# A change to a kernel

A Trainium2 kernel in raw Bass. Each change is traced through the code before it is run; then its result is given, and at the end why.

## The inputs

From the reference program:

~~~python
D_MODEL = 1024
BATCH = 1
SEQ = 256
DEPTH = 1
N_MEM = 256
EPS = 1e-6
FOX_HEADS = 8
FOX_HEAD_DIM = 64
FOX_WIDTH = FOX_HEADS * FOX_HEAD_DIM
Q_BLOCK = 128
GDN_HEADS = 4
GDN_HEAD_DIM = 128
GDN_WIDTH = GDN_HEADS * GDN_HEAD_DIM
CONV_WIDTH = 4
CHUNK = 64
MIX_WIDTH = FOX_WIDTH + GDN_WIDTH
IN_PROJ_SIZES = (FOX_WIDTH, FOX_WIDTH, FOX_WIDTH, FOX_HEADS,
                 GDN_WIDTH, GDN_WIDTH, GDN_WIDTH, GDN_WIDTH, GDN_HEADS, GDN_HEADS)
IN_PROJ_WIDTH = sum(IN_PROJ_SIZES)
SPLIT_POINTS = tuple(np.cumsum(IN_PROJ_SIZES)[:-1].tolist())
MEM_HEADS = 4
MEM_HEAD_DIM = D_MODEL // MEM_HEADS
D_FF = 2816
FFN_RESIDUAL_WEIGHT = 0.5
CONV_WIDTH_2 = D_MODEL
CONV_TAPS = 31
DIFF_HEADS = 8
DIFF_HEAD_DIM = 64
DIFF_V_DIM = 2 * DIFF_HEAD_DIM
QK_WIDTH = DIFF_HEADS * 2 * DIFF_HEAD_DIM
ATTN_WIDTH = DIFF_HEADS * DIFF_V_DIM
ROPE_THETA = 500000.0
ROPE_DIM = DIFF_HEAD_DIM // 4
IN_SIZES = (CONV_WIDTH_2, CONV_WIDTH_2, QK_WIDTH, QK_WIDTH, ATTN_WIDTH, D_MODEL, D_MODEL)
def setup_inputs(seed=0):
    out = dict(first_inputs(seed))
    for name, value in second_inputs(seed + 1).items():
        if name != "x":
            out[name + "_2"] = value
    return out
def setup_inputs(seed=0):
    import zlib
    import numpy as np
    out = dict(_drawn_inputs(seed))
    spreads = {}
    factors = {'ffn1_post_norm': 3.338,
     'gdn_out_norm': 3.304,
     'mix_post_norm': 2.901,
     'mem_pre_norm': 3.858,
     'mem_kv_norm': 2.733,
     'mem_post_norm': 3.343,
     'ffn2_pre_norm': 4.346,
     'ffn2_post_norm': 6.842,
     'norm1_g_2': 6.874,
     'conv_dw_b_2': 64.0,
     'conv_ln_g_2': 43.695,
     'conv_ln_b_2': 64.0,
     'b_pw2_2': 64.0,
     'q_norm_g_2': 8.0,
     'k_norm_g_2': 8.0,
     'lambda_q1_2': 64.0,
     'lambda_k1_2': 64.0,
     'lambda_q2_2': 8.0,
     'lambda_k2_2': 8.0,
     'subln_g_2': 39.775,
     'norm2_g_2': 6.784,
     'router_bias_2': 8.0}
    for name, (base, spread) in spreads.items():
        noise = np.random.default_rng([zlib.crc32(name.encode()), seed]).standard_normal(out[name].shape)
        drawn = base * np.exp(spread * noise) if base else spread * noise
        out[name] = __import__('jax').numpy.asarray(drawn.astype(out[name].dtype))
    for name, factor in factors.items():
        out[name] = (out[name] * factor).astype(out[name].dtype)
    return out
~~~

## The kernel

This version passes the check below. Parts that the changes do not touch are left out, as marked.

~~~python
from contextlib import ExitStack
import math
import numpy as np
import concourse.bass as bass
from concourse import mybir
F32 = mybir.dt.float32
F32R = mybir.dt.float32r
I32 = mybir.dt.int32
ALU = mybir.AluOpType
ACT = mybir.ActivationFunctionType
AX = mybir.AxisListType
P = 128
D = 1024
DC = D // P
S = 256
T = S // P
EPS = 1e-6
D_FF = 2816
FB = 256
NF = D_FF // FB
N_EXP = 64
NS = 4
SLOT = DC * 512 + 2 * D
# ... lines 24 to 28 left out
ARENA = 16448
class Steps:
    def __init__(self, eng, own):
        self.eng, self.own, self.count = eng, own, {}
    def __call__(self, ins, sem=None):
        sem = self.own if sem is None else sem
# ... lines 35 to 39 left out
        self.eng, self.full, self.free, self.n = eng, full, free, 0
# ... lines 41 to 52 left out
class Banks:
    def __init__(self, eng, full, free, banks):
        self.eng, self.full, self.free, self.banks, self.n = eng, full, free, banks, 0
    def fill(self):
        if self.n >= len(self.banks):
            self.eng.wait_ge(self.free, self.n - len(self.banks) + 1)
        self.n += 1
        return self.banks[(self.n - 1) % len(self.banks)]
    def take(self):
        self.n += 1
        self.eng.wait_ge(self.full, self.n)
        return self.banks[(self.n - 1) % len(self.banks)]
# ... lines 65 to 79 left out
def program(nc, A, out, ctx):
# ... lines 81 to 90 left out
    h = sb("h", [P, T, D])
    xn = sb("xn", [P, T, D])
# ... lines 93 to 101 left out
    earlier = sb("earlier", [P, 8, 8])
    eps = sb("eps", [P, 1])
    eps4 = sb("eps4", [P, 1])
    stat = sb("stat", [P, 32])
    sm = sb("sm", [P, 528])
    gainb = [sb(f"gainb{i}", [P, D]) for i in range(2)]
    preg = sb("preg", [P, 5, DC])
    arena = sb("arena", [P, ARENA])
    ps = [ctx.enter_context(nc.psum_tensor(f"bank{i}", [P, 512], F32)) for i in range(8)]
    hybrid_gates = nc.dram_tensor("hybrid_gates", [2, P, T, D], F32).ap()
    def view(t, start, shape):
        v = t[:, start:start + int(np.prod(shape))]
        names = "abcd"[:len(shape)]
        if len(shape) > 1:
            v = v.rearrange(f"p ({' '.join(names)}) -> p {' '.join(names)}",
                            **{k: s for k, s in zip(names, shape)})
        return v
    def carve(start, *shape):
        end = start + int(np.prod(shape))
        assert end <= ARENA, (start, shape)
        return view(arena, start, shape), end
    def every(ap, *shape):
        for _ in shape:
# ... lines 125 to 131 left out
    v_step, a_step, g_step = sem("vector_step"), sem("scalar_step"), sem("gpsimd_step")
# ... lines 133 to 139 left out
    mod_full, mod_free = sem("mod_parts_full"), sem("mod_parts_set")
    MOD_BANKS = (4, 5, 6, 7)
    release = []
    handed = []
    passed = []
    class Pe:
        def __init__(self, eng):
# ... lines 147 to 152 stand in the diff
            self.eng.wait_ge(loaded[b % NS], 16 * LOADS * (b // NS + 1))
            return b % NS
        def get(self):
            self.sets += 1
# ... lines 157 to 160 left out
        def released(self):
            release.append((psum_full, self.q.n))
    class Vec:
# ... lines 164 to 169 left out
        def ask(self):
            self.eng.sem_inc(scalar_in, 1)
        def answer(self):
            self.outs += 1
            self.eng.wait_ge(scalar_out, self.outs)
        def hand(self):
            b = self.q.take()
            handed.append((b, self.q.n))
            return b
        def pass_on(self, n):
            for _ in range(n):
                self.q.n += 1
                passed.append(((self.q.n - 1) % 8, self.q.n))
# ... lines 183 to 196 left out
    class Act:
        def __init__(self, eng):
            self.eng, self.do = eng, Steps(eng, a_step)
            self.mods = Banks(eng, mod_full, mod_free, MOD_BANKS)
# ... lines 201 to 205 left out
        def put(self):
            self.eng.sem_inc(scalar_out, 1)
# ... lines 208 to 214 left out
        def bank(self):
            self.hands += 1
            return ps[handed[self.hands - 1][0]]
        def hand(self):
            self.hands += 1
            return handed[self.hands - 1]
        def full(self, hand):
            self.eng.wait_ge(psum_full, hand[1])
            return ps[hand[0]]
        def root_table(self):
            self.do(self.eng.activation(stat[:, 30:31], eps[:], ACT.Sqrt))
    def act_norm(a, src):
        for t in range(T):
# ... lines 228 to 230 left out
            a.do(a.eng.activation(xn[:, t], src[:, t], ACT.Square, accum_out=stat[:, t:t + 1]))
            a.do(a.eng.activation(stat[:, 2 + t:3 + t], stat[:, t:t + 1], ACT.Sqrt, bias=eps[:],
                                  scale=1.0 / D))
            a.put()
        while a.between:
            a.between.pop(0)()
    def vec_norm_tile(v, src, t):
        v.answer()
        v.do(v.eng.reciprocal(stat[:, 4 + t:5 + t], stat[:, 2 + t:3 + t]))
        v.do(v.eng.tensor_scalar(xn[:, t], src[:, t], stat[:, 4 + t:5 + t], None, ALU.mult))
    def vec_norm(v, src):
        for t in range(T):
            vec_norm_tile(v, src, t)
            v.feed()
    BY_TILE = ((0, 0), (0, 1), (1, 0), (1, 1))
    BY_HALF = ((0, 0), (1, 0), (0, 1), (1, 1))
    def act_bank_norm(a, bank, weight, order):
        part = {1.0: eps, 0.5: eps4}[weight]
        scale = 1.0 / (D * weight * weight)
# ... lines 250 to 255 stand in the diff
            else:
# ... lines 257 to 275 stand in the diff
            b = v.q.take()
            if gain is None:
                v.do(v.eng.tensor_copy(dst[:, c:c + 2, :], view(ps[b], 0, (2, S))), psum_free)
            else:
                for k in range(2):
# ... lines 281 to 285 left out
    def vec_to_features_shared(v, dst, chunks, gain=None, shift=None):
        for c in range(0, chunks, 2):
# ... lines 288 to 291 left out
            if gain is None:
                ins = v.eng.tensor_copy(dst[:, c:c + 2, :], view(ps[b], 0, (2, S)))
            else:
                for k in range(2):
                    one = slice(c + k, c + k + 1)
                    more = (None, ALU.mult) if shift is None else \
# ... lines 298 to 303 left out
    def act_to_features(a, dst, chunks, gain=None, shift=None):
        for c in range(2, chunks, 4):
            b = a.take()
            if gain is None:
                a.eng.activation(dst[:, c:c + 2, :], view(ps[b], 0, (2, S)), ACT.Copy)\
                 .then_inc(psum_free, 1)
            else:
                for k in range(2):
                    one = slice(c + k, c + k + 1)
                    how, more = (ACT.Copy, {}) if shift is None else \
# ... lines 314 to 316 left out
                ins.then_inc(psum_free, 1)
    def pe_tiles_to_features(pe, src, chunks):
        banks = [pe.q.fill() for _ in range(0, chunks, 2)]
        full = pe.q.n
# ... lines 321 to 330 stand in the diff
            for k in range(2):
                for t in range(T):
                    ins = pe.eng.transpose(ps[b][:, k * S + t * P:k * S + (t + 1) * P],
                                           src(c + k, t), ident[:])
# ... lines 335 to 338 left out
    def pe_tokens(pe, lhs, n=512, bias=None):
        w = wide[pe.slot()]
        for t in range(T):
            b = pe.q.fill()
            for c in range(DC):
                ins = pe.eng.matmul(ps[b][:, 0:n], lhs[:, c, t * P:(t + 1) * P], w[:, c, 0:n],
                                    start=c == 0, stop=c == DC - 1 and bias is None)
            if bias is not None:
# ... lines 347 to 356 left out
                                        w[:, c, (f + k) * P:(f + k + 1) * P], rhs[:, c, :],
                                        start=c == 0, stop=c == DC - 1)
            ins.then_inc(psum_full, 1)
        pe.released()
# ... lines 361 to 373 stand in the diff
        a.root_table()
        act_bank_norm(a, lambda t, n: a.full(got[2 * n + t]), 1.0, BY_HALF)
    def weight(name):
        w = A[name]
# ... lines 378 to 381 left out
    class Sp:
        def __init__(self, eng):
            self.eng, self.block = eng, 0
        def load(self, parts):
# ... lines 386 to 390 left out
            assert len(pairs) == LOADS
# ... lines 392 to 397 left out
    ff_sg, ff_end = carve(0, 2, S)
    ff_tmp, ff_end = carve(ff_end, 2, S)
    addr = {t: nc.lookup_mloc(x).addr for t, x in (("arena", arena), ("xn", xn), ("xT", xT))}
    def parts_at(name, where, start, *shape):
        return nc.alloc_sbuf_tensor_at(name, [P, *shape], F32R, offset=addr[where] + 4 * start)
    ff_h = [parts_at(f"hidden_{x}", "arena", ff_end + i * 4 * S, 2, 2, S)
            for i, x in enumerate(("high", "low"))]
    ff_end += 8 * S
    PIECE = 8 * S
    ff_w = [[parts_at(f"w{p}_{x}", "arena", ff_end + (2 * p + i) * PIECE,
                      *((DC, 2, P) if p < 2 else (2, D)))
             for i, x in enumerate(("high", "low"))] for p in range(3)]
    assert ff_end + 6 * PIECE <= ARENA
    last_down = [parts_at(f"last_w2_{x}", "arena", ff_end + i * PIECE, 2, D)
                 for i, x in enumerate(("high", "low"))]
    x_high = parts_at("x_high", "xn", 0, DC, S)
    x_low = parts_at("x_low", "xT", 0, DC, S)
    PAIRS = ((0, 0), (0, 1), (1, 0))
    ff_bank = lambda t, n: ps[2 * t + n]
# ... lines 417 to 420 left out
    def ff_sems(tag):
        return [sem(f"{tag}_{x}") for x in ("gu_full", "silu_set", "hidden_set", "down_done")]
    def ff_weight_sems(tag):
        return [[sem(f"{tag}_{x}{p}") for p in range(3)] for x in ("high_set", "low_set")]
# ... lines 425 to 427 left out
    def act_cut_x(a, gain):
        got = [a.hand() for _ in range(DC // 2)]
        for k, hand in enumerate(got):
            bank = a.full(hand if k < 2 else got[-1] if k == 2 else hand)
            bank = ps[hand[0]]
            for m in range(2):
                c = 2 * k + m
                ins = a.eng.activation(x_high[:, c, :], bank[:, m * S:(m + 1) * S], ACT.Copy,
                                       scale=gain[:, c:c + 1])
            ins.then_inc(x_high_set, 1)
    def vec_cut_x(v, gain):
        for k in range(DC // 2):
            b = v.hand()
# ... lines 441 to 448 left out
    def pe_ff(pe, tag, n):
        gu_full, _, hidden_set, down_done = ff_sems(tag)
        _, low_set = ff_weight_sems(tag)
        assert pe.q.n % 8 == 4
        def second(a, j, first, last):
# ... lines 454 to 456 left out
            order = [(f, t) for f in range(2) for t in range(T)]
            for f, t in sorted(order, key=lambda x: x[1]) if last else order:
                for i, (w, x) in enumerate(PAIRS):
                    for m in range(2):
                        ins = pe.eng.matmul(
                            ff_bank(t, m)[:], ff_h[x][:, a % 2, f, t * P:(t + 1) * P],
# ... lines 463 to 465 left out
                if f == 1 and (last or t == T - 1):
                    ins.then_inc(down_done, 1)
        for a, j in rounds(pe.eng, n, PEEL):
# ... lines 469 to 471 left out
            for f in range(2):
                pe.eng.wait_ge(low_set[f], b + 1)
                bank = ps[4 + 2 * (a % 2) + f]
                for k in range(2):
                    for c in range(DC):
                        if a == f == k == c % 2 == 0:
                            pe.get()
                        for i, (w, x) in enumerate(PAIRS):
                            ins = pe.eng.matmul(bank[:, k * S:(k + 1) * S],
# ... lines 481 to 502 left out
    def act_ff(ac, tag, n, base):
        gu_full, silu_set, hidden_set, down_done = ff_sems(tag)
        high_set, _ = ff_weight_sems(tag)
# ... lines 506 to 511 left out
        for a, j in rounds(ac.eng, n, PEEL):
# ... lines 513 to 524 left out
            if 1 <= a < n - 1:
                ac.eng.wait_ge(down_done, b)
# ... lines 527 to 529 left out
    def vec_ff(v, tag, n, base):
        _, silu_set, hidden_set, down_done = ff_sems(tag)
# ... lines 532 to 538 left out
        for a, j in rounds(v.eng, n, PEEL):
            b = a + NS * j
            if a >= PEEL:
                v.eng.wait_ge(down_done, b - 1)
            for f in range(2):
# ... lines 544 to 548 left out
                v.eng.wait_ge(hidden_step, steps + 1)
                v.eng.tensor_copy(high, hid).then_inc(hidden_step, 1)
                v.eng.wait_ge(hidden_step, steps + 2)
                v.eng.tensor_tensor(low, hid, high.bitcast(F32), ALU.subtract)\
                 .then_inc(hidden_set, 1)
                if a + 1 < n:
                    cut(a + 1, j, f)
            cut(a, j, 2)
        v.eng.wait_ge(down_done, n)
    cut_ahead = {}
    def dense(tag, gain_at, first, scale, shift):
        base = []
        down_done = ff_sems(tag)[3]
        def pe_part(pe):
            base.append(pe.block)
            pe_tiles_to_features(pe, strided(xn), DC)
            pe_ff(pe, tag, NF)
            pe_mods(pe, (scale, shift))
        def vec_part(v):
            if first:
                v.ask()
                v.ask()
            vec_norm(v, h)
            if first:
                vec_cut_first(v, tag, base[0], 0)
                v.eng.wait_ge(gains_loaded, 16 * PRE_GAINS)
            vec_cut_x(v, preg[:, gain_at])
# ... lines 576 to 582 stand in the diff
            if first:
                act_cut_first(a, tag, base[0], 0)
                a.eng.wait_ge(gains_loaded, 16 * PRE_GAINS)
            act_cut_x(a, preg[:, gain_at])
            if first:
                act_cut_first(a, tag, base[0], 1)
            act_ff(a, tag, NF, base[0])
# ... lines 590 to 592 left out
            def bank(t, n):
                a.eng.wait_ge(down_done, NF + t)
                return ff_bank(t, n)
            act_bank_norm(a, bank, 0.5, BY_TILE)
# ... lines 597 to 600 left out
        def sp_part(sp):
# ... lines 602 to 604 left out
            for i in range(NF):
                at = slice(i * FB, (i + 1) * FB)
                if first and i == 0:
                    for k, w in enumerate((wg, wu)):
                        sp.eng.dma_start(wide[0][:, :, k * FB:(k + 1) * FB], w[:, :, at])\
                          .then_inc(first_gu_loaded, 16)
                    sp.load(lambda s: [(down[s][:, 0], wd[0, :, 0]),
                                       (down[s][:, 1, 0:512], wd[0, :, 1, 0:512]),
                                       (down[s][:, 1, 512:D], wd[0, :, 1, 512:D])])
                    continue
                sp.load(lambda s: [(wide[s][:, :, 0:FB], wg[:, :, at]),
                                   (wide[s][:, :, FB:2 * FB], wu[:, :, at]),
# ... lines 617 to 624 left out
    params.append((cT[:], A["c_2"][0].rearrange("(p c) -> p c", c=DC)))
# ... lines 626 to 633 left out
    params.append((ada_bias[:], A["b_ada_2"][0].rearrange("(j p c) -> p j c", j=6, c=DC)))
    params.extend((ada_gain[:, i], A[n][0].rearrange("(p c) -> p c", c=DC))
                  for i, n in enumerate(("norm1_g_2", "norm2_g_2")))
    mod_parts = view(arena, 13348, (2, D))
    mod_rows = nc.dram_tensor("modulation_rows", [2, GROUPS4, 2, D], F32).ap()
# ... lines 639 to 649 left out
            ins.then_inc(full, 1)
            yield
    def pe_mods(pe, which):
        pe.eng.wait_ge(c_set, 1)
# ... lines 654 to 660 stand in the diff
                b = a.mods.take()
                a.do(a.eng.activation(mod_parts[:, k // 2, k % 2 * 512:k % 2 * 512 + 512],
                                      ps[b][:], ACT.Copy), mod_free)
            return evict
        a.between = [one(k) for k in range(4)]
    def pool_mod_columns(eng, block):
        eng.wait_ge(mod_free, 4 * (block + 1))
# ... lines 668 to 677 left out
        both = modT[:, 2 * block:2 * block + 2]
# ... lines 679 to 685 left out
    def sp_mod(sp, which):
        for n in range(2):
            sp.project("w_ada_2", which * D + n * 512)
    gain_order = [n for s, n in zip("ABCD", (
        "ffn1_post_norm", "mix_post_norm", "mem_post_norm", "ffn2_post_norm")) if s in STAGES]
    STAGE_PARTS = {"A": dense("ffn1", 0, True, SCALE1, SHIFT1),
                   "D": dense("ffn2", 4, False, SCALE2, SHIFT2)}
    FH, FD = 8, 64
    GH, GD, CH = 4, 128, 64
# ... lines 695 to 702 left out
    def mixer():
# ... lines 704 to 722 left out
        tiles = [view(tail[3], D, (FH, P)), view(tail[1], 0, (FH, S))]
        softT = [view(tail[2], 0, (FH, P)), view(tail[0], 0, (2 * FH, P))]
        Mb = view(tail[2], D, (T, GH, P))
# ... lines 726 to 728 left out
        mix = xn
# ... lines 730 to 742 left out
        nF = xn[0:FH, 0, 512:512 + S]
# ... lines 744 to 792 left out
        def pe_part(pe):
            mm, tr, wait = pe.eng.matmul, pe.eng.transpose, pe.eng.wait_ge
            assert pe.q.n % 8 == 4
            pe_tiles_to_features(pe, strided(xn), DC)
# ... lines 797 to 800 left out
            def features(w, f):
# ... lines 802 to 807 left out
                if f:
                    release.append((act_full, to_act.n))
            def tokens(w, t):
# ... lines 811 to 815 left out
                if t:
                    release.append((act_full, to_act.n))
# ... lines 818 to 831 left out
            def key_products(rhs):
                for t in range(T):
                    b = to_vec.fill()
                    for hd in range(GH):
                        at = slice(t * P, (t + 1) * P)
                        ins = mm(ps[b][:, hd * P:(hd + 1) * P], kT[:, hd, at], rhs[:, hd, at],
                                 start=True, stop=True)
                    ins.then_inc(vec_full, 1)
            def scores(t):
                kw = (t + 1) * P
                for heads in bank_heads(t, FH):
                    b = to_vec.fill()
                    for k, hd in enumerate(heads):
                        r = slice(FD * (hd % 2), FD * (hd % 2 + 1))
# ... lines 846 to 851 left out
            def soft_to_keys(t, i):
                def go():
                    wait(exps_set, t + 1)
                    b = to_act.fill()
                    for n, (hd, k) in enumerate(soft_blocks[t][i:i + 4]):
                        ins = tr(ps[b][:, n * P:(n + 1) * P], tiles[t][:, hd, k * P:(k + 1) * P],
# ... lines 858 to 889 left out
            release.append((vec_full, to_vec.n))
# ... lines 891 to 992 left out
            for n in range(chunks):
                t, r0 = n // 2, CH * (n % 2)
                r = slice(r0, r0 + CH)
                at = slice(t * P + r0, t * P + r0 + CH)
# ... lines 997 to 1001 left out
                if n:
# ... lines 1003 to 1006 left out
                    for hd in range(GH):
                        mm(ps[read][r, hd * P:(hd + 1) * P], qdT[:, hd, at], state[:, hd, :],
# ... lines 1009 to 1012 left out
                if grown is not None:
# ... lines 1014 to 1023 left out
            w = [wide[pe.slot()] for _ in range(2)]
            banks = [pe.q.fill() for _ in range(4)]
            def product(half):
                for n in range(2):
                    for t in range(T):
                        for c in range(4 * half, 4 * half + 4):
                            ins = mm(ps[banks[2 * n + t]][:], xT[:, c, t * P:(t + 1) * P],
# ... lines 1031 to 1034 left out
                    if half:
                        release.append((psum_full, pe.q.n - 2 * (1 - n)))
            product(0)
            rows = [to_vec.fill() for _ in range(2)]
# ... lines 1039 to 1043 left out
                    if t and k % 2:
                        ins.then_inc(vec_full, 1)
            wait(gdn_features, 2)
            product(1)
            to_vec.emptied()
# ... lines 1049 to 1057 stand in the diff
            done = [0]
            def convolve(pair):
                wait(padded_set, pair + 1)
                for i in range(4):
                    for c in (2 * pair, 2 * pair + 1):
# ... lines 1063 to 1127 left out
            do(e.reciprocal(rr, ss))
# ... lines 1129 to 1159 left out
            for t in range(T):
                kw = (t + 1) * P
                for heads in bank_heads(t, FH):
                    b = mine.take()
                    of = slice(heads[0], heads[-1] + 1, 2)
                    do(tt(tiles[t][:, of, :], view(ps[b], 0, (len(heads), kw)),
                          along(Fq[:, t, of], kw), ALU.add), vec_free)
                diag = tiles[t][:, :, t * P:kw]
                do(tt(diag, diag, every(causal[:], FH), ALU.add))
                do(e.tensor_reduce(mx[:, t], tiles[t], AX.X, ALU.max))
# ... lines 1170 to 1173 left out
            def fox_values(t):
                if t == 0:
                    wait(exps_set, 2)
                    do(e.reciprocal(rden, den))
# ... lines 1178 to 1201 left out
            for n in range(chunks):
                t, r0 = n // 2, CH * (n % 2)
                r = slice(r0, r0 + CH)
# ... lines 1205 to 1223 left out
            do(e.reciprocal(orr, oss))
            for t in range(T):
                do(tt(o[:, t], o[:, t], along(orr[:, t], P), ALU.mult))
                do(tt(mix[:, t, 512:1024].rearrange("p (h d) -> p h d", h=GH), o[:, t],
                      gz[:, t].rearrange("p (h d) -> p h d", h=GH), ALU.mult))
                e.sem_inc(mixed, 1)
            for k in range(2):
# ... lines 1231 to 1237 stand in the diff
            act_to_features(a, xT, DC, preg[:, 1])
            mine = Banks(a.eng, act_full, act_free, ACT_BANKS)
            wait(gates_set, RAW)
            do(f(beta, raw[:, :, 8:12], ACT.Sigmoid))
# ... lines 1242 to 1251 left out
            def conv_part(part):
                wait(conv_set, part + 1)
                at = conv[:, 4 * part:4 * part + 4, :]
                do(f(at, at, ACT.Silu))
# ... lines 1256 to 1287 left out
            def fox_exps(t):
                wait(max_set, t + 1)
                for hd in range(FH):
                    do(f(tiles[t][:, hd, :], tiles[t][:, hd, :], ACT.Exp,
# ... lines 1292 to 1325 left out
    def memory():
        MH, HC = 4, 2
# ... lines 1328 to 1331 left out
        val, e = carve(e, T, D)
# ... lines 1333 to 1337 left out
        def mem_rows():
            flat = ring[mem_block[0] % NS][:]
            return view(flat, 0, (T, D)), view(flat, T * D, (T, D))
        mem_set, mem_ready = sem("mem_set"), sem("mem_scales_set")
        SQUARES, NORMED, FEATURES = 1, 2, 3
        def pe_transposes(pe, to):
            left = list(range(0, DC, 2))
            def bank():
                if not mem_block:
                    mem_block.append(pe.block)
                    pe.slot()
                    pe.eng.wait_ge(mem_set, NORMED)
                src = strided(mem_rows()[1])
                c = left.pop(0)
                b = to.fill()
                for k in range(2):
                    for t in range(T):
                        ins = pe.eng.transpose(ps[b][:, k * S + t * P:k * S + (t + 1) * P],
                                               src(c + k, t), ident[:])
                ins.then_inc(to.full, 1)
                if not left:
                    release.append((to.full, to.n))
            return bank
        def vec_scale(v):
            v.eng.wait_ge(mem_set, SQUARES)
            v.do(v.eng.reciprocal(stat[:, 24:26], stat[:, 22:24]))
            v.eng.sem_inc(mem_ready, 1)
        def act_squares(a):
            rows, normed = mem_rows()
            a.eng.wait_ge(loaded[mem_block[0] % NS], 16 * LOADS * (mem_block[0] // NS + 1))
            for t in range(T):
                a.do(a.eng.activation(normed[:, t], rows[:, t], ACT.Square,
                                      accum_out=stat[:, 20 + t:21 + t]))
            a.do(a.eng.activation(stat[:, 22:24], stat[:, 20:22], ACT.Sqrt, bias=eps[:],
                                  scale=1.0 / D))
            a.eng.sem_inc(mem_set, 1)
        def act_scale(a):
            rows, normed = mem_rows()
            a.eng.wait_ge(mem_ready, 1)
            for t in range(T):
                a.do(a.eng.activation(normed[:, t], rows[:, t], ACT.Copy,
                                      scale=stat[:, 24 + t:25 + t]))
# ... lines 1380 to 1388 left out
        def sp_rows(sp):
            src = A["mem"].rearrange("b (t p) d -> p (b t) d", p=P)
            sp.load(lambda s: [(view(ring[s][:], 0, (T, D))[:, t, a:b], src[:, t, a:b])
                               for t, a, b in ((0, 0, D), (1, 0, 512), (1, 512, D))])
        def pe_part(pe):
            mm, tr = pe.eng.matmul, pe.eng.transpose
            pe.eng.wait_ge(mem_set, FEATURES)
            for _ in range(2):
                pe_features(pe, memT)
            pe_tokens(pe, memT)
            pe_tiles_to_features(pe, strided(xn), DC)
            w = wide[pe.slot()]
            mine = len(release)
            release.append(None)
# ... lines 1403 to 1410 left out
            for _ in range(2):
                pe_features(pe, xT)
            pe.get()
            for t in range(T):
                for hd in range(0, MH, 2):
                    b = pe.q.fill()
                    for k in range(2):
                        for c in range(HC):
                            at = (hd + k) * HC + c
                            ins = mm(ps[b][:, k * S:(k + 1) * S], qT[:, at, t * P:(t + 1) * P],
                                     kT[:, at, :], start=c == 0, stop=c == HC - 1)
# ... lines 1422 to 1446 left out
        def vec_part(v):
            e, do = v.eng, v.do
            vec_norm(v, h)
# ... lines 1450 to 1463 left out
            scale = (MH / D) ** 0.5
# ... lines 1465 to 1471 left out
            v.ask()
            for t in range(T):
                v.answer()
                do(e.reciprocal(den[:, t], den[:, t]))
# ... lines 1476 to 1484 left out
                            "p h m q -> p (h m) q"), view(ps[b], 0, (4, P))), psum_free)
            v.feed()
            take(oT, 4)
            v.leave_out(LEFT_OUT)
# ... lines 1489 to 1495 stand in the diff
            for t in range(T):
                for hd in range(MH):
                    a.do(a.eng.activation(soft[:, t, hd, :], soft[:, t, hd, :], ACT.Exp,
                                          bias=mx[:, t, hd:hd + 1],
                                          accum_out=den[:, t, hd:hd + 1]))
                a.put()
# ... lines 1502 to 1517 left out
    BIAS0 = ARENA - D
    bias_rows, _ = carve(BIAS0, D)
# ... lines 1520 to 1522 left out
    def vec_gated_product(v, bank, gate, banks_done):
        def gated(t, n):
            at = slice(n * 512, (n + 1) * 512)
            v.do(v.eng.tensor_tensor(xn[:, t, at], bank(t, n)[:], gate[:, at], ALU.mult))
# ... lines 1527 to 1529 left out
        for t in range(T):
            v.eng.wait_ge(banks_done, 2 + t)
            gated(t, 1)
            v.do(v.eng.tensor_tensor(h[:, t], h[:, t], xn[:, t], ALU.add))
            v.ask()
    def hybrid():
        TAPS, MAPS, HD, HEADS = 31, 16, 64, 8
# ... lines 1537 to 1541 left out
        val, e = carve(e, T, D)
# ... lines 1543 to 1545 left out
        assert e <= BIAS0
        kT0 = qk_T0 + HEADS * S
        sq = view(arena, kT0, (T, MAPS, HD))
        rot_a, rot_b = (view(arena, kT0 + i * 512, (2 * T, MAPS, 8)) for i in range(2))
        tap_rows = arena[0:TAPS + 3, qk0 + 2048:qk0 + 2048 + D]
        tiles = [view(arena, 0, (MAPS, P)), view(arena, qk0, (MAPS, S))]
        softT = xT[:].rearrange("p c s -> p (c s)").rearrange("p (b q) -> p b q", q=P)
        y_attn = view(arena, qk_T0, (T, D))
        gate_attn = view(arena, kT0, (T, D))
        gate_conv = view(arena, 0, (T, D))
        gate1 = gainb[0][:]
        gate_parts = xn[:, 0].rearrange("p (n k) -> p n k", n=2)
        scratch = [xn[:, 1], view(arena, qk0, (D,))]
        gate_stored, gate_back = sem("hybrid_gate_stored"), sem("hybrid_gate_back")
        convT = xn
# ... lines 1561 to 1605 left out
        def pe_part(pe):
            mm, tr = pe.eng.matmul, pe.eng.transpose
            assert pe.q.n % 8 == 4, pe.q.n
            pe_tiles_to_features(pe, strided(xn), DC)
# ... lines 1610 to 1614 left out
            def features(to):
# ... lines 1616 to 1624 left out
                release.append((to.full, to.n))
            def tokens(to, w, lhs, t, bias=None):
                b = to.fill()
                for c in range(DC):
                    ins = mm(ps[b][:], lhs[:, c, t * P:(t + 1) * P], w[:, c, :], start=c == 0,
                             stop=c == DC - 1 and bias is None)
                if bias is not None:
                    ins = mm(ps[b][:], bias[0], bias[1], start=False, stop=True)
                ins.then_inc(to.full, 1)
            def projected(to):
# ... lines 1635 to 1637 left out
                release.append((to.full, to.n))
# ... lines 1639 to 1654 left out
            def scores(t):
                kw = (t + 1) * P
                for maps in bank_heads(t, MAPS):
                    b = to_vec.fill()
                    for k, m in enumerate(maps):
                        r = slice(HD * (m % 2), HD * (m % 2 + 1))
# ... lines 1661 to 1664 left out
            def soft_to_keys(t):
                wait(soft_set, t + 1)
                blocks = [(hd, k) for hd in range(HEADS) for k in range(t + 1)]
                for i in range(0, len(blocks), 4):
                    b = to_vec.fill()
                    for n, (hd, k) in enumerate(blocks[i:i + 4]):
                        ins = tr(ps[b][:, n * P:(n + 1) * P],
                                 tiles[t][:, 2 * hd, k * P:(k + 1) * P], ident[:])
# ... lines 1673 to 1701 left out
            for _ in range(4):
                projected(to_act)
            conv_to_tokens(0)
            for _ in range(2):
                projected(to_act)
            conv_to_tokens(1)
            for _ in range(2):
# ... lines 1709 to 1718 left out
            for _ in pe_mod_parts(pe, act_full, to_act.fill):
                release.append((act_full, to_act.n))
# ... lines 1721 to 1733 left out
            w = [wide[pe.slot()] for _ in range(2)]
# ... lines 1735 to 1741 left out
            release.append((vec_full, to_vec.n))
            y_features(0)
            tokens(to_vec, w[1], acc, 1, bias[1])
            release.append((vec_full, to_vec.n))
            w = [wide[pe.slot()] for _ in range(2)]
            for t in range(T):
# ... lines 1748 to 1751 left out
                for n in range(2):
                    tokens(to_vec, w[n], xT, t)
                    if t:
                        release.append((vec_full, to_vec.n))
            assert pe.q.n % 8 == 0, pe.q.n
            to_act.emptied()
            ring_left.append((vec_free, to_vec.n))
        def vec_part(v):
# ... lines 1760 to 1762 left out
            vec_norm(v, h)
# ... lines 1764 to 1777 left out
            for bits in (2.0 ** -5, 2.0 ** -15, None):
                part = float(np.float32(left)) if bits is None else round(left / bits) * bits
# ... lines 1780 to 1788 left out
            v.ask()
            do(e.memset(u[:, :, 0:TAPS - 1], 0.0))
            v.answer()
# ... lines 1792 to 1824 left out
            for i in range(2):
                at = slice(i * T, (i + 1) * T)
                do(tt(sq, qk[:, at], qk[:, at], ALU.mult))
                do(e.tensor_reduce(ss[:, at], sq, AX.X, ALU.add))
            v.ask()
            wait(convT_set, 4)
            do(tt(mean, sums[:, :, 0], sums[:, :, 1], ALU.add))
            do(ts(mean, mean, -1.0 / D, None, ALU.mult))
            v.ask()
            v.answer()
            do(e.reciprocal(ss, ss))
# ... lines 1836 to 1848 left out
            v.answer()
            do(e.reciprocal(var, var))
# ... lines 1851 to 1859 left out
            for t in range(T):
                for maps in bank_heads(t, MAPS):
                    b = mine.take()
                    dst = tiles[t][:, maps[0]:maps[-1] + 1:2, :]
                    got = view(ps[b], 0, (len(maps), (t + 1) * P))
                    if t:
                        do(cp(dst[:, :, 0:P], got[:, :, 0:P]))
                    do(tt(dst[:, :, t * P:], got[:, :, t * P:], every(causal[:], len(maps)),
                          ALU.add), vec_free)
                do(e.tensor_reduce(mx[:, t], tiles[t], AX.X, ALU.max))
                do(ts(mx[:, t], mx[:, t], -HD ** -0.5, None, ALU.mult))
                v.ask()
            def weigh(t):
                kw = (t + 1) * P
                do(e.reciprocal(den[:, t], den[:, t]))
                do(ts(den[:, t, 1::2], den[:, t, 1::2], lam[:, 2:3], None, ALU.mult))
                do(tt(tiles[t], tiles[t], along(den[:, t], kw), ALU.mult))
                do(tt(tiles[t][:, 0::2, :], tiles[t][:, 0::2, :], tiles[t][:, 1::2, :], ALU.add))
# ... lines 1878 to 1884 left out
            def attended(t):
                for c in range(0, D, 512):
# ... lines 1887 to 1891 left out
                v.ask()
            def sub_norm(t):
                v.answer()
                do(e.reciprocal(oss[:, t], oss[:, t]))
# ... lines 1896 to 1900 left out
            def conv_part(t, n):
                at = slice(n * 512, (n + 1) * 512)
                b = mine.take()
                do(tt(xn[:, t, at], ps[b][:], gate_conv[:, t, at], ALU.mult), vec_free)
            def merged(t):
                do(tt(y_attn[:, t], y_attn[:, t], xn[:, t], ALU.add))
# ... lines 1907 to 1911 left out
            v.answer()
            weigh(0)
            keys(0)
            v.ask()
            attended(0)
            v.answer()
# ... lines 1918 to 1931 left out
            def product(t):
                for n in range(2):
                    at = slice(n * 512, (n + 1) * 512)
                    b = mine.take()
                    do(tt(xn[:, t, at], ps[b][:], gate1[:, at], ALU.mult), vec_free)
                do(tt(h[:, t], h[:, t], xn[:, t], ALU.add))
                v.ask()
# ... lines 1939 to 1944 left out
        def act_part(a):
# ... lines 1946 to 1951 left out
            a.put()
# ... lines 1953 to 1985 left out
            a.put()
# ... lines 1987 to 1992 left out
            do(f(var, var, ACT.Sqrt, bias=eps[:], scale=1.0 / D))
            a.put()
# ... lines 1995 to 2012 left out
            def exps(t):
                a.get()
                for m in range(MAPS):
                    do(f(tiles[t][:, m, :], tiles[t][:, m, :], ACT.Exp, scale=HD ** -0.5,
                         bias=mx[:, t, m:m + 1], accum_out=den[:, t, m:m + 1]))
                a.put()
# ... lines 2019 to 2032 left out
            a.put()
            a.get()
            do(f(oss[:, 1], oss[:, 1], ACT.Sqrt, bias=eps[:], scale=1.0 / P))
            a.put()
# ... lines 2037 to 2040 left out
        gate_scratch = view(arena, kT0 + 1024, (D,))
        def sp_part(sp):
            for lo in (0, D, 512, D + 512, *range(2 * D, 6 * D, 512)):
                sp.project("w_in_2", lo)
            sp_mod(sp, GATE1)
            for lo in range(6 * D, 7 * D, 512):
# ... lines 2047 to 2054 left out
    def experts():
        GROUPS, PER, TOP_GROUPS, SCALE = 8, 8, 4, 2.5
        SEATS, LANES, STEPS = 32, 4, 32
# ... lines 2058 to 2060 left out
        def rounded(name, start, *shape):
            n = int(np.prod(shape))
            assert start + n <= ARENA
            return parts_at(name, "arena", start, *shape), start + n
# ... lines 2065 to 2096 left out
        assert e <= BIAS0
        ties, x = carve(tables0, N_EXP)
        order, x = carve(x, N_EXP)
# ... lines 2100 to 2107 left out
        assert x <= tables0 + 2 * D
# ... lines 2109 to 2117 left out
        packed = [x[:].rearrange("p a b -> p (a b)").rearrange("p (c n) -> p c n", c=DC)
                  for x in (xn, xT)]
# ... lines 2120 to 2138 left out
        PIECE_C = DC // 4
# ... lines 2140 to 2157 left out
        def pe_part(pe):
            mm, tr, wait = pe.eng.matmul, pe.eng.transpose, pe.eng.wait_ge
            for _ in pe_mod_parts(pe, psum_full, pe.q.fill):
# ... lines 2161 to 2163 left out
            pe_tiles_to_features(pe, strided(xn), DC)
# ... lines 2165 to 2182 left out
            base.append(pe.block)
            s = pe.slot()
            def shared_gu(f, k):
                for c in range(DC):
                    at = slice((2 * k + f) * P, (2 * k + f + 1) * P)
                    ins = mm(ps[4 + f][:, k * S:(k + 1) * S], wide[s][:, c, at], xT[:, c, :],
# ... lines 2189 to 2198 left out
            def pick(q, k):
                bank = ps[6 + k % 2]
                for n in range(2):
                    c = 2 * k + n
                    for t in range(T):
                        for x, part in enumerate((tok_high, tok_low)):
                            ins = mm(bank[:, n * 256:(n + 1) * 256], part[:, t, c, :],
# ... lines 2206 to 2224 left out
            few = slice(0, N_EXP)
# ... lines 2226 to 2237 left out
            mm(ps[7][few, 200:202], order[few], number[few, N_EXP:N_EXP + 2], start=True, stop=True)
# ... lines 2239 to 2255 left out
            for t in range(T):
                at = slice(t * P, (t + 1) * P)
                mm(ps[6][:, at], turnT[few, at], now, start=True, stop=False)
                mm(ps[6][:, at], ones[few], shift, start=False, stop=True)
                ins = mm(ps[6][:, S + t * P:S + (t + 1) * P], gatesT[few, at], now, start=True,
# ... lines 2261 to 2266 left out
            release.append((shared_done, 1))
# ... lines 2268 to 2276 left out
            for i in range(STEPS):
# ... lines 2278 to 2281 left out
                for part in range(4):
                    wait(gu_in[part], 16 * LANES * (i + 1))
                    for c in range(PIECE_C * part, PIECE_C * (part + 1)):
                        for g, s in enumerate(lanes):
                            at = half * P + g * SEATS
                            ins = mm(ps[4 + half][SEATS * g:SEATS * (g + 1), :],
                                     packed[q % 2][:, c, at:at + SEATS], wide[s][:, c, :],
# ... lines 2289 to 2306 left out
                for n in range(2):
                    if more:
                        wait(packed_set, 4 * (q + 1) + 2 * half + n + 1)
                    for j in range(2):
                        for g, s in enumerate(lanes):
                            r = slice(SEATS * g, SEATS * (g + 1))
# ... lines 2313 to 2326 left out
        def vec_part(v):
# ... lines 2328 to 2429 left out
            def choose(q):
                at = slice(2 * LANES * q, 2 * LANES * (q + 1))
# ... lines 2432 to 2503 left out
        def sp_part(sp):
# ... lines 2505 to 2514 left out
            def piece(g, x, k, **how):
                at = slice(PIECE_C * k, PIECE_C * (k + 1))
# ... lines 2517 to 2553 left out
    def _(eng):
        pe = Pe(eng)
        eng.wait_ge(consts, 1)
        for i, (pe_part, _, _, _) in enumerate(stages):
# ... lines 2558 to 2562 left out
    def _(eng):
# ... lines 2564 to 2566 left out
        for i, (_, vec_part, _, _) in enumerate(stages):
# ... lines 2568 to 2572 left out
    def _(eng):
# ... lines 2574 to 2577 left out
        for i, (_, _, act_part, _) in enumerate(stages):
# ... lines 2579 to 2588 left out
    def _(eng):
# ... lines 2590 to 2643 left out
    def _(eng):
        sp = Sp(eng)
        eng.dma_start(h[:], A["x"].rearrange("b (t p) d -> p (b t) d", p=P)).then_inc(x_loaded, 16)
        for _, _, _, sp_part in stages:
# ... lines 2648 to 2661 left out
~~~

## The check

Each version is built for the chip and then run in the instruction-level simulator with its race detector on. The run must end, and the outputs must be finite and agree with the reference within bounds. A version can fail by a data race, a semaphore race, a deadlock, NaN or inf, wrong values, a read of memory that it has not written, or a refusal by the build. The simulator fills memory that was never written with NaN and refuses most reads of bytes that still belong to an earlier tile.

## Change 1, to the kernel above

~~~diff
--- before.py
+++ after.py
@@ -147,6 +147,7 @@
             self.eng, self.q = eng, Queue(eng, psum_full, psum_free)
             self.mods = Banks(eng, mod_full, mod_free, MOD_BANKS)
             self.block = self.sets = 0
+            self.mods_before = None
         def slot(self):
             b = self.block
             self.block += 1
@@ -250,6 +251,7 @@
         for t, n in order:
             a.do(a.eng.activation(xn[:, t, n * 512:(n + 1) * 512], bank(t, n)[:], ACT.Square,
                                   accum_out=stat[:, 8 + 2 * t + n:9 + 2 * t + n]))
+            a.put()
             if n == 0:
                 a.do(a.eng.activation(stat[:, 12 + t:13 + t], stat[:, 8 + 2 * t:9 + 2 * t],
                                       ACT.Identity, bias=part[:], scale=scale))
@@ -257,19 +259,19 @@
                 a.do(a.eng.activation(stat[:, 14 + t:15 + t], stat[:, 9 + 2 * t:10 + 2 * t],
                                       ACT.Sqrt, bias=stat[:, 12 + t:13 + t], scale=scale))
                 a.put()
-    def vec_residual(v, bank):
+    def vec_residual(v, bank, start, order):
         g = v.gain()
-        for t in range(T):
-            tiles = [bank(t, n) for n in range(2)]
+        scaled = view(arena, start, (T, D))
+        for t, n in order:
+            at = slice(n * 512, (n + 1) * 512)
             v.answer()
-            v.do(v.eng.reciprocal(stat[:, 16 + t:17 + t], stat[:, 14 + t:15 + t]))
-            for n in range(2):
-                at = slice(n * 512, (n + 1) * 512)
-                v.do(v.eng.scalar_tensor_tensor(xn[:, t, at], tiles[n][:],
-                                                stat[:, 16 + t:17 + t], g[:, at],
-                                                ALU.mult, ALU.mult))
-            v.do(v.eng.tensor_tensor(h[:, t], h[:, t], xn[:, t], ALU.add))
-            v.ask()
+            v.do(v.eng.tensor_tensor(scaled[:, t, at], bank(t, n)[:], g[:, at], ALU.mult))
+            if n:
+                v.answer()
+                v.do(v.eng.reciprocal(stat[:, 16 + t:17 + t], stat[:, 14 + t:15 + t]))
+                v.do(v.eng.scalar_tensor_tensor(h[:, t], scaled[:, t], stat[:, 16 + t:17 + t],
+                                                h[:, t], ALU.mult, ALU.add))
+                v.ask()
         v.eng.sem_inc(gain_used, 1)
     def vec_to_features(v, dst, chunks, gain=None, tell=True):
         for c in range(0, chunks, 2):
@@ -321,10 +323,14 @@
         for t in range(T):
             pe.get()
             for c in range(chunks):
+                if pe.mods_before is not None and t == c % 2 == 0:
+                    assert banks[c // 2] == MOD_BANKS[c // 2]
+                    pe.eng.wait_ge(mod_free, pe.mods_before + c // 2 + 1)
                 ins = pe.eng.transpose(ps[banks[c // 2]][:, c % 2 * S + t * P:c % 2 * S + (t + 1) * P],
                                        src(c, t), ident[:])
                 if t == T - 1 and c % 2:
                     ins.then_inc(psum_full, 1)
+        pe.mods_before = None
     def pe_to_features(pe, src, chunks):
         for c in range(0, chunks, 2):
             b = pe.q.fill()
@@ -361,13 +367,8 @@
     def pe_product(pe, lhs):
         for _ in range(2):
             pe_tokens(pe, lhs)
-    def vec_product_residual(v):
-        got = [v.hand() for _ in range(3)]
-        def bank(t, n):
-            if t and n:
-                got.append(v.hand())
-            return ps[got[2 * n + t]]
-        vec_residual(v, bank)
+    def vec_product_residual(v, start):
+        vec_residual(v, lambda t, n: ps[v.hand()], start, BY_HALF)
         v.give_back(4)
     def act_product_norm(a):
         got = [a.hand() for _ in range(4)]
@@ -576,7 +577,7 @@
             if first:
                 vec_cut_first(v, tag, base[0], 1)
             vec_ff(v, tag, NF, base[0])
-            vec_residual(v, ff_bank)
+            vec_residual(v, ff_bank, ff_end + 2 * PIECE, BY_TILE)
         def act_part(a):
             a.root_table()
             act_norm(a, h)
@@ -654,7 +655,7 @@
         for _ in which:
             for _ in pe_mod_parts(pe, mod_full, pe.mods.fill):
                 release.append((mod_full, pe.mods.n))
-        pe.eng.wait_ge(mod_free, pe.mods.n)
+        pe.mods_before = pe.mods.n - len(MOD_BANKS)
     def act_mods(a):
         def one(k):
             def evict():
@@ -1049,9 +1050,9 @@
         def vec_part(v):
             e, do, wait = v.eng, v.do, v.eng.wait_ge
             tt, ts, cp = e.tensor_tensor, e.tensor_scalar, e.tensor_copy
+            vec_norm(v, h)
             do(e.memset(qkvP[:, :, 0:PAD], 0.0))
             do(e.memset(bias16[:, 8:12], 0.0))
-            vec_norm(v, h)
             vec_to_features_shared(v, xT, DC, preg[:, 1])
             v.feed()
             mine = Banks(e, vec_full, vec_free, VEC_BANKS)
@@ -1231,7 +1232,7 @@
                 b = mine.take()
                 do(cp(xT[:, 4 + 2 * k:6 + 2 * k, :], view(ps[b], 0, (2, S))), vec_free)
                 e.sem_inc(gdn_features, 1)
-            vec_product_residual(v)
+            vec_product_residual(v, 0)
         def act_part(a):
             f, do, wait = a.eng.activation, a.do, a.eng.wait_ge
             act_norm(a, h)
@@ -1489,7 +1490,7 @@
             v.feed()
             v.ask()
             cut_ahead["vec"](v)
-            vec_product_residual(v)
+            vec_product_residual(v, 12288)
         def act_part(a):
             act_norm(a, h)
             a.get()
~~~

### Trace

1. The diff, hunk by hunk.
- `Pe.__init__`: new Python field `mods_before`.
- `act_bank_norm`: one more `a.put()` (`scalar_out`) after each Square.
- `vec_residual`: takes `start` and `order`; bank times gain goes to arena view `scaled`, then one `scalar_tensor_tensor` updates `h`.
- `pe_tiles_to_features`: per-bank waits on `mod_free`.
- `vec_product_residual`: hands are taken lazily, BY_HALF.
- `dense`: `scaled` at `ff_end + 2 * PIECE`, BY_TILE.
- `pe_mods`: its final `mod_free` wait becomes a record.
- Mixer: two memsets move after `vec_norm`; residual start 0. Memory: residual start 12288.

2. Do the puts match the answers? BY_TILE puts: (0,0) 1; (0,1) 2 and 3; (1,0) 4; (1,1) 5 and 6. Vector answers before each product and again where `if n:` holds: 1; 2, 3; 4; 5, 6. BY_HALF gives 1; 2; 3, 4; 5, 6 on both sides. Answers 3 and 6 (BY_TILE), or 4 and 6 (BY_HALF), follow the Sqrt that writes `stat[:, 14 + t]`, so the reciprocal reads the right column. The asks remain two, one per finished `h` tile, as `act_norm` needs.

3. Can ScalarE and VectorE meet in one PSUM bank? The Trainium skill's PSUM page says two engines' reads of one bank and quadrant collide. ScalarE issues Square through `a.do`, then `a.put()`; a sequencer increment alone would not show completion. The body of `Steps.__call__` is partly left out, but the kept Sqrt-then-`put` handoff uses the same wrapper to publish a result that VectorE reads. The vector product of bank (t,n) comes after that put. ScalarE is then in a later bank: for BY_HALF, bank 1 while VectorE reads bank 0. The Identity and Sqrt read no PSUM bank. No bank is shared at one time.

4. Does VectorE reach tile 1 of the feed-forward before TensorE finishes it? `vec_ff` waits only for `down_done` = 11. Rounds give 10 + 2 = 12 increments. ScalarE's `bank` waits for `NF + t`, which is 12 for t = 1, before Square, and answer 4 follows it. That chain orders banks 2 and 3 for VectorE.

5. Where does the dense `scaled` lie? `ff_end` is 4·256 + 8·256 = 3072, PIECE is 2048, so it spans 7168..9216, exactly the high part of p = 1. `last_down` is 3072..7168, `ff_h` is 1024..3072, `mod_parts` is 13348..15396. The last reader of the p = 1 high part is the gate/up work of round 10. It precedes the last down products in TensorE order, and matmuls complete in program order, so `down_done` 11 covers it. The tile-1 products that may still run read `last_down` and `ff_h`. No overlap.

6. Is the hand order right? `vec_part` is traced before `act_part`, as the order of the engine bodies shows. Lazy `ps[v.hand()]` follows (0,0), (1,0), (0,1), (1,1), giving hands 0, 1, 2, 3. ScalarE uses `got[2 * n + t]`, the same: 0, 1, 2, 3. `pe_product` fills by n then t. ScalarE waits for `psum_full` itself through `a.full`, so it does not need VectorE's take; there is no cycle. `give_back(4)` comes after all four reads.

7. The removed `mod_free` wait. `pool_mod_columns` waits for `4 * (block + 1)` and ScalarE evicts k = 0..3, so each `pe_mods` fills four banks. For stage A, `mods.n` is 4, `mods_before` is 0, and the waits are 1, 2, 3, 4 for banks 4, 5, 6, 7. For D they are 5..8. `t == c % 2 == 0` selects c = 0, 2, 4, 6 on tile 0, the first write of each bank. The new assertion requires banks 4..7; mixer and hybrid both assert `pe.q.n % 8 == 4` before the call. Both visibly transpose right after that assertion.

8. Could something have relied on the old wait? Every `psum_full` increment sits at t = T-1, after all four tile-0 waits. Consumers of the transposes are therefore still behind all evictions, so later arena writes over `mod_parts` keep that ordering. The evictions depend on `mod_full` and `act_norm`, not on these transposes; no deadlock is visible. TensorE writing bank 4 while ScalarE reads bank 5 is a different-bank access. Banks 0..3 are safe too: `pe.get()` waits on `vec_norm`, which follows the residual on VectorE.

9. Operands. `tensor_tensor` has one PSUM input and an SBUF gain row. `scalar_tensor_tensor` reads `scaled`, a [P,1] scalar and `h`, all in SBUF from partition 0. The in-place write of `h` has identical input and output patterns. The factor order changes only rounding. Each half of `scaled` is written before the joined read, in both orders: for t = 0 under BY_HALF, first (0,0), then (0,1).

10. Memsets. `qkvP` padding and `bias16[:, 8:12]` are now written after `vec_norm`, still on VectorE and before `vec_to_features_shared`. The norm touches `xn`, `h`, `stat`. The visible convolution reader waits for `padded_set`. Uses of `bias16` are left out.

11. Mixer `scaled`, 0..2048. `product(1)` reads `xT` and ring slots, not the arena. The mixer layout and the place of `memT`, which TensorE can read at the start of memory, are left out; no collision is printed.

12. Memory `scaled`, 12288..14336. It crosses both parts of p = 2 (11264..15360). What `cut_ahead` fills is left out; `vec_ff` cuts p = 0, 1 of the next round and p = 2 inside the round itself, so p = 2 need not be live early. ScalarE's stage-D `act_norm` needs both asks before its own cuts. If `oT`, apparently the product's left operand, lay here, TensorE would race with the first write; its place is left out, and `cut_ahead` already writes arena before the product residual, which shows that operands were placed apart from parts of it. The end is below 16448.

13. Early DMA into 7168..9216 for the next stage (hybrid's `tap_rows`) would be a further risk, but `qk0` and the waits are left out.

14. Weighing. Counts, bank order, hand order and deferred waits all agree. The riskiest new access is the `scaled` write over arena bytes. In the dense stage `v.eng.wait_ge(down_done, n)` closes it; the two product residuals rest on hidden layouts. No printed line yields a fault, so the forecast is a pass, with a data race on the arena as the main alternative.

Verdict before the run: it passes the check (chance of passing: 75 in 100).

### Result

The version passed the check. It also gave the right result on a Trainium2 chip.

## Why change 1 passed

A near version failed with a data race:

~~~text
PsumBankConflict: PSUM bank conflict (core 0): Activation READ(bank0) and the earlier DVE READ(bank0) both use PSUM bank 0, partitions 0-31, and nothing orders them: the earlier instruction is DVE instruction #112 and engine Activation is only synchronized with DVE instructions through #111.
Prior Instruction I-7351 : DVE TensorTensor wait:S[ffn1_down_done]>=11 out=[dt.float32@arena_set+7168:[[16448, 128], [1, 512]]] in=[dt.float32@bank0_set:[[512, 128], [1, 512]], dt.float32@gainb0_set:[[1024, 128], [1, 512]]] op=AluOpType.mult  update:S[vector_step]++1
[cut]
~~~

From that version to this one:

~~~diff
--- before.py
+++ after.py
@@ -252,4 +252,5 @@
             a.do(a.eng.activation(xn[:, t, n * 512:(n + 1) * 512], bank(t, n)[:], ACT.Square,
                                   accum_out=stat[:, 8 + 2 * t + n:9 + 2 * t + n]))
+            a.put()
             if n == 0:
                 a.do(a.eng.activation(stat[:, 12 + t:13 + t], stat[:, 8 + 2 * t:9 + 2 * t],
@@ -264,4 +265,5 @@
         for t, n in order:
             at = slice(n * 512, (n + 1) * 512)
+            v.answer()
             v.do(v.eng.tensor_tensor(scaled[:, t, at], bank(t, n)[:], g[:, at], ALU.mult))
             if n:
@@ -554,4 +556,5 @@
                     cut(a + 1, j, f)
             cut(a, j, 2)
+        v.eng.wait_ge(down_done, n)
     cut_ahead = {}
     def dense(tag, gain_at, first, scale, shift):
@@ -575,8 +578,5 @@
                 vec_cut_first(v, tag, base[0], 1)
             vec_ff(v, tag, NF, base[0])
-            def bank(t, n):
-                v.eng.wait_ge(down_done, NF + t)
-                return ff_bank(t, n)
-            vec_residual(v, bank, ff_end + 2 * PIECE, BY_TILE)
+            vec_residual(v, ff_bank, ff_end + 2 * PIECE, BY_TILE)
         def act_part(a):
             a.root_table()
~~~

The easiest place to break is a feed-forward output bank, which two engines now read piecewise. ScalarE squares `bank(t, n)` and VectorE multiplies the same bank by the gain. The PSUM page counts two engines' reads of one bank and quadrant as a collision.

In `act_bank_norm` the `a.put()` directly after each Square, and in `vec_residual` the `v.answer()` directly before each product, order the pair. BY_TILE gives puts 1; 2, 3; 4; 5, 6 and answers 1; 2, 3; 4; 5, 6. BY_HALF gives 1; 2; 3, 4; 5, 6 on both sides. ScalarE goes on to a bank that VectorE has not reached and never returns.

The near version lacked both lines. Its message names the DVE `TensorTensor` reading `bank0_set` and writing `arena_set+7168`, held only by `ffn1_down_done` >= 11, against an Activation read of bank 0. That semaphore shows that TensorE has filled the bank; it orders neither reader against the other. The Activation instruction is likely the Square of (0,0); the message does not print it.

The kernel before the change read the banks only after the answer that follows the tile's Sqrt, so both Squares of that tile were over. The deciding rule is in the message and agrees with the PSUM page.

The trace in hindsight. The forecast was right. Step 3 decided it: it named the read-against-read rule and the put after each Square with the product behind it, the very handoff that the near version lacked; step 2 supplied matching counts.

Step 4 is loosely worded in "waits only for `down_done` = 11": `vec_ff` also waits for `b - 1` in its loop, up to 9 when b = 10; what the step needs, that 11 is the highest value, is true. Its 10 + 2 = 12 holds.

Recounted and sound: 7168..9216 in step 5 (the message prints 7168) and the `mod_free` waits 1..4 in step 7.

Steps 3, 10, 11, 12 and 13 rest partly on left-out lines. Step 12 also guesses from `cut_ahead`, and leaves out that 12288..14336 overlaps `mod_parts` at 13348. The pass settles those layout doubts for the simulator; the chip run gave the right result.

To carry over. When a change lets VectorE read a PSUM bank that ScalarE also reads, look for a handoff after ScalarE's read of each bank and before VectorE's; a wait on TensorE's completion does not order two readers.
